# A change to a kernel

A Trainium2 kernel in Tile. Each change is traced through the code before it is run; then its result is given, and at the end why.

## The inputs

From the reference program:

~~~python
D_MODEL = 1024
BATCH = 1
SEQ = 512
DEPTH = 2
DEC_BATCH = 8
DEC_SEQ = 1
PAST_LEN = 4096
PAGE_SIZE = 128
N_EVEN = (DEPTH + 1) // 2
N_ODD = DEPTH // 2
CONV_W = 4
CHUNK = 64
EPS = 1e-6
GDN_HEADS = 8
GDN_DK = 128
GDN_DV = 128
GDN_KW = GDN_HEADS * GDN_DK
GDN_VW = GDN_HEADS * GDN_DV
GDN_CONV_DIM = 2 * GDN_KW + GDN_VW
GLA_HEADS = 4
GLA_DK = D_MODEL // 2 // GLA_HEADS
GLA_DV = D_MODEL // GLA_HEADS
GLA_KW = GLA_HEADS * GLA_DK
GLA_VW = GLA_HEADS * GLA_DV
GLA_RANK = 16
GLA_TAU = 16.0
SSD_DI = 2 * D_MODEL
SSD_P = 64
SSD_HEADS = SSD_DI // SSD_P
SSD_N = 128
SSD_G = 4
SSD_CONV_DIM = SSD_DI + 2 * SSD_G * SSD_N
EVEN_SPLITS = (GDN_KW, GDN_KW, GDN_VW, GDN_VW, GDN_HEADS, GDN_HEADS, GLA_KW, GLA_KW, GLA_VW, GLA_VW, GLA_RANK)
EVEN_IN = sum(EVEN_SPLITS)
EVEN_OUT = GDN_VW + GLA_VW
ODD_SPLITS = (SSD_DI, SSD_CONV_DIM, SSD_HEADS)
ODD_IN = sum(ODD_SPLITS)
kernel_name = 'hybrid_gdn_gla_ssd_decode_step'
_first_inputs = setup_inputs
~~~

The reference program's inputs, by name, type and shape:

~~~text
x_prompt: float32 [1, 512, 1024]
x_sample: float32 [8, 1, 1024]
state_gdn_conv: float32 [1, 8, 3, 3072]
state_gdn: float32 [1, 8, 8, 128, 128]
state_gla: float32 [1, 8, 4, 128, 256]
state_ssd_conv: float32 [1, 8, 3, 3072]
state_ssd: float32 [1, 8, 32, 64, 128]
e_pre_g: float32 [1, 1024]
e_post_g: float32 [1, 1024]
e_w_in: float32 [1, 1024, 7200]
e_conv_w: float32 [1, 4, 3072]
e_conv_b: float32 [1, 3072]
gdn_a_log: float32 [1, 8]
gdn_dt_bias: float32 [1, 8]
gdn_norm_g: float32 [1, 128]
gla_w_lr: float32 [1, 16, 512]
gla_b_lr: float32 [1, 512]
gla_norm_g: float32 [1, 256]
e_w_out: float32 [1, 2048, 1024]
o_pre_g: float32 [1, 1024]
o_post_g: float32 [1, 1024]
o_w_in: float32 [1, 1024, 5152]
ssd_conv_w: float32 [1, 4, 3072]
ssd_conv_b: float32 [1, 3072]
ssd_dt_bias: float32 [1, 32]
ssd_a_log: float32 [1, 32]
ssd_d: float32 [1, 32]
ssd_norm_g: float32 [1, 2048]
o_w_out: float32 [1, 2048, 1024]
~~~

## The kernel

This version passes the check below. Parts that the changes do not touch are left out, as marked.

~~~python
from contextlib import ExitStack
import concourse.bass as bass
import concourse.tile as tile
from concourse import mybir
from concourse._compat import with_exitstack
from concourse.masks import make_identity
F32 = mybir.dt.float32
F32R = mybir.dt.float32r
BF16 = mybir.dt.bfloat16
U8 = mybir.dt.uint8
AF = mybir.ActivationFunctionType
ALU = mybir.AluOpType
MULT, ADD, SUB, MIN, MAX, POW = ALU.mult, ALU.add, ALU.subtract, ALU.min, ALU.max, ALU.pow
P = 128
D = 1024
NK = D // P
TP = 512
NS = 8
T = TP + NS
HALF = (slice(0, 256), slice(256, T))
GROUPS = ((0, 1), (2, 3, 4))
C = 128
NC = TP // C
EPS = 1e-6
GH = 8
LH = 4
SH = 32
SG = 4
E_K, E_V, E_GG, E_B, E_A = 1024, 2048, 3072, 4096, 4104
E_LQ, E_LK, E_LV, E_LG, E_LR = 4112, 4624, 5136, 6160, 7184
O_X, O_B, O_C, O_DT = 2048, 4096, 4608, 5120
DKS = float(128 ** -0.5)
POOL_SPLIT = ((0, 8), (5, 8), (3, 8), (0, 8))
NXR = 2
PSET = ()
HEADN = 2
HEADT = ("dec", 2)
BG = 5
WARM = 17
AT = (2, 4, 6, 6, 7)
WEN = "dp"
STAGE = ("st", 4)
FINE = 0
SLOW = (3, 4)
SQD = ((0, 0), (1, 0), (2, 0), (3, 0))
SHARE = ((0, 0),(1,0), (2, 0), (3, 0), (4, 0)), ((0, 0), (2, 0))
LAST = (5, {7: ("dec", 2), 6: ("st",), 5: ("mix",)}), (4, {7: ("dec", 2), 6: ("st",)})
ALIAS = {}
# ... lines 49 to 93 left out
):
# ... lines 95 to 97 left out
    cst = ctx.enter_context(tc.tile_pool(name="cst", bufs=1))
    wrk = ctx.enter_context(tc.tile_pool(name="wrk", bufs=1))
    drm = ctx.enter_context(tc.tile_pool(name="drm", bufs=1, space=bass.MemoryType.DRAM))
    psm = ctx.enter_context(tc.tile_pool(name="psm", bufs=1, space=bass.MemoryType.PSUM))
    BUFS = {
# ... lines 103 to 105 left out
    npo = [0]
    phase = [0]
    PBUFS = {"pj": 2, "po": 1, "pf": 1, "pr": 2, "px": 1, "ps": 1}
    uid = [0]
    def sb(shape, dt=F32, tag="f1"):
        uid[0] += 1
        return wrk.tile(shape, dt, name=f"{tag}_{uid[0]}", tag=tag, bufs=BUFS[tag])
    def const(shape, name, dt=F32):
        return cst.tile(shape, dt, name=name)
    def bank(tag):
        uid[0] += 1
        if tag == "ps" and phase[0] == 2:
            tag = "pr"
        if tag == "pc":
            tag = "ps"
        if tag == "po":
            tag = ("po", "pf")[npo[0] % 2 if phase[0] < 2 else 0]
            npo[0] += 1
        return psm.tile([P, 512], F32, name=f"{tag}_{uid[0]}", tag=tag, bufs=PBUFS[tag])
    def scratch(shape, name):
        return drm.tile(shape, F32, name=name)
    def c4(ap):
        return ap.rearrange("p (c t) -> p c t", c=NC)
    def bc3(ap, n):
        return ap.unsqueeze(2).to_broadcast([ap.shape[0], ap.shape[1], n])
    def tt(eng, out, a, b, op):
        eng.tensor_tensor(out, a, b, op=op)
    def stt(out, a, s, b, op0, op1):
        dve.scalar_tensor_tensor(out, a, s, b, op0=op0, op1=op1)
    def chunk(c):
        return slice(c * C, (c + 1) * C)
    def chunk_sums(out, src):
        for c in range(NC):
            dve.tensor_tensor_scan(out[:, chunk(c)], ones[0:src.shape[0], :], src[:, chunk(c)], 0.0, op0=MULT, op1=ADD)
    def load_rows(main, extra, tags, between=None):
        rows = []
        for i in range(NC + 1):
            if i == 2 and between:
                between()
            src = main[i * P:(i + 1) * P, :] if i < NC else extra
            rows.append([])
            for q in range(2):
                xt = sb([P, TP], tag=tags[2 * i + q])[0:src.shape[0], :]
                dma(xt, src[:, q * TP:(q + 1) * TP])
                rows[i].append(xt)
        return rows
    def load_w(w, row0, col0):
        raw = sb([P, NK, P], tag="raw")
        dma(raw, w[row0:row0 + D, col0:col0 + P].rearrange("(k p) c -> p k c", p=P))
        return raw
    def xblock(rows, i, k):
        return rows[i][k // 4][:, (k % 4) * P:(k % 4 + 1) * P]
# ... lines 158 to 172 left out
    def early():
        dma(grow, e_pre_g[0].rearrange("(t f) -> t f", f=P))
        first.append(load_w(e_w_in[0], 0, E_K))
    xrow = load_rows(x_prompt[0], x_sample[:, 0, :], ["kq"] * 8 + ["ap"] * 2, early)
    wsm = sb([P, NK, P], tag="raw")
# ... lines 178 to 197 left out
    def load_wk(w, ks, col0):
        raw = sb([P, NK, P], tag="raw")
        for h in range(2):
            src = w[ks[4 * h] * P:(ks[4 * h] + 4) * P, col0:col0 + P]
            dma(raw[:, 4 * h:4 * h + 4], src.rearrange("(k p) c -> p k c", p=P))
        return raw
# ... lines 204 to 208 left out
    PJ = ["pj", "pj"]
    def split_w(raw, tag="w", parts=1, fine=None):
        out = []
        for r in range(parts):
# ... lines 213 to 216 left out
            if fine:
                for k, eng in ((slice(0, 4), fine[0]), (slice(4, 8), fine[1])):
                    act.activation(wh[:, k], rv[:, k], AF.Copy)
                    norms.append(eng.tensor_tensor(wl[:, k], rv[:, k], wh[:, k].bitcast(F32), op=SUB))
                return [(wh[:, k, :], wl[:, k, :]) for k in range(NK)]
            act.activation(wh, rv, AF.Copy)
            n_, m_ = POOL_SPLIT[3 if phase[0] == 0 and bg else phase[0]]
            m_ = m_ * n // NK if (nsplit[0] % 10 in PSET if PSET and phase[0] == 2 else n_ and nsplit[0] % n_ == n_ - 1) else 0
            for eng, k in ((dve, slice(0, n - m_)), (pool, slice(n - m_, n))):
                if k.start < k.stop:
# ... lines 227 to 230 left out
    def project_half(wts, rhs, b):
        ps = bank(PJ[npj[0] % len(PJ)])[:, 0:HALF[b].stop - HALF[b].start]
        npj[0] += 1
        for k in range(NK):
            uh, ul = rhs[k]
            wh, wl = wts[k]
            pe.matmul(ps, wh, uh[b], start=(k == 0), stop=False)
            pe.matmul(ps, wh, ul[b], start=False, stop=False)
            i0 = pe.matmul(ps, wl, uh[b], start=False, stop=(k == NK - 1))
        lastmm[:] = [i0.ins]
        return ps
    def project(wts, rhs):
        return [project_half(wts, rhs, b) for b in range(2)]
    def split_tile(tag):
        if tag == "u":
            return sb([P, 256], F32R, tag="ua"), sb([P, T - 256], F32R, tag="ub")
        t = sb([P, T], F32R, tag=tag)
        return t[:, HALF[0]], t[:, HALF[1]]
    def tick():
        for _ in range(BG):
            if bg and next(bg[0], None) is None:
                bg.pop(0)
    def drain():
        while bg:
            if next(bg[0], None) is None:
                bg.pop(0)
    later = []
    def run_later():
        for s in later:
            s[0] -= 1
        for s in [s for s in later if s[0] <= 0]:
            later.remove(s)
            with tc.issue_after(lastmm[0]):
                s[1]()
    def proj(w, col0, rhs, row0=0):
        tick()
        r = project(split_w(load_w(w, row0, col0)), rhs)
        run_later()
        return r
    def hsl(ap, b):
        return ap[:, HALF[b]]
    def rsqrt_cols(out, ssum, scale, eps):
        pool.tensor_scalar(out, ssum, scale, eps, op0=MULT, op1=ADD)
        return pool.tensor_tensor(out, out, nhalf[0:out.shape[0], 0:out.shape[1]], op=POW)
    def norm_turn(rows, out, gain, tags, shared=False):
# ... lines 276 to 278 left out
        def scales(c):
            n = P if c < NC else NS
            for q in range(2):
                if shared and q == 0:
                    junk = sb([P, TP], BF16, tag="dec")
                    dve.scalar_tensor_tensor(junk[0:n, :], rows[c][q], 1.0 / D, rows[c][q], op0=MULT, op1=MULT, accum_out=ss[0:n, c, q:q + 1])
                elif (c, q) in SQD:
                    dve.scalar_tensor_tensor(out[c][q], rows[c][q], 1.0 / D, rows[c][q], op0=MULT, op1=MULT, accum_out=ss[0:n, c, q:q + 1])
                else:
                    junk = sb([P, TP], BF16, tag="jk")
                    act.activation(junk[0:n, :], rows[c][q], AF.Square, scale=1.0 / 32.0, accum_out=ss[0:n, c, q:q + 1])
            if shared and c in SLOW:
                tt(pool, rs[0:n, c:c + 1], ss[0:n, c, 0:1], ss[0:n, c, 1:2], ADD)
                pool.tensor_scalar(rs[0:n, c:c + 1], rs[0:n, c:c + 1], 1.0, EPS, op0=MULT, op1=ADD)
            else:
                stt(rs[0:n, c:c + 1], ss[0:n, c, 0:1], EPS, ss[0:n, c, 1:2], ADD, ADD)
            norms.append(pool.tensor_tensor(rs[0:n, c:c + 1], rs[0:n, c:c + 1], nhalf[0:n, 0:1], op=POW))
        def half(b, between={}):
            for c in GROUPS[b]:
                if not (shared and b):
                    scales(c)
            for q in range(2):
                for c in GROUPS[b]:
                    dve.tensor_scalar(out[c][q], rows[c][q], rs[0:rows[c][q].shape[0], c:c + 1], None, op0=MULT)
            for k in range(NK):
# ... lines 304 to 306 left out
                    pe.transpose(ps[:, i * P:i * P + n], xblock(out, c, k), ident[0:n, 0:n])
                pv = ps[:, 0:HALF[b].stop - HALF[b].start]
                uh, ul = u[k]
                i1 = act.activation(uh[b], pv, AF.Copy, scale=gain(k))
                i2 = dve.scalar_tensor_tensor(ul[b], pv, gain(k), uh[b].bitcast(F32), op0=MULT, op1=SUB)
                for f in between.get(k, ()):
                    with tc.issue_after(i1.ins), tc.issue_after(i2.ins):
                        f()
        return u, half, scales
    u0, half, scales = norm_turn(xrow, xrow, lambda k: gpre[:, k:k + 1], ["u"] * NK, True)
    wts = [split_w(first[0], fine=(dve, pool))]
    between = {k: [] for k in range(NK)}
    for k, f in zip(AT, (lambda: wts.append(split_w(wsm, fine=WE)), lambda: scales(2), lambda: scales(3), lambda: scales(4), lambda: half(1))):
        between[k].append(f)
    WE = {"pp": (pool, pool), "dp": (dve, pool), "dd": (dve, dve), "pd": (pool, dve)}[WEN]
    half(0, between)
    xrs = [const([P, 3 + T], f"xr{i}") for i in range(NXR)]
    for xr in xrs:
        pool.memset(xr[:, 0:3], 0.0)
    xri = [0]
    sm = sb([P, T], tag="smt")
    for b in range(2):
        for i, dst in ((0, xrs[0][:, 3:3 + T]), (1, sm)):
            ph = project_half(wts[i], u0, b)
            i1 = act.activation(hsl(dst, b), ph, AF.Copy)
    start = ExitStack()
    start.enter_context(tc.issue_after(lastmm[0]))
    start.enter_context(tc.issue_after(i1.ins))
    vps = bank("pr")
    for j, n in ((2, nv), (0, 120), (1, 120)):
        pe.transpose(vps[:, j * P:j * P + n], vrow[j][0:n, :], ident[0:n, 0:n])
    vcol = const([P, nv], "vcol")
    act.activation(vcol, vps[:, 2 * P:2 * P + nv], AF.Copy)
    vhalf = const([P, nv], "vhalf")
    act.activation(vhalf, vps[:, 2 * P:2 * P + nv], AF.Copy, scale=0.5)
    cvw = [const([P, 120], f"cvw{j}") for j in range(2)]
    for j in range(2):
        act.activation(cvw[j], vps[:, j * P:j * P + 120], AF.Copy, scale=0.5)
    start.close()
    def vec(nm, i=0, half=False):
        t = vhalf if half else vcol
        return t[:, voff[nm] + i:voff[nm] + i + 1]
    last1 = const([P, P], "last1")
    pool.memset(last1, 0.0)
    pool.affine_select(last1, last1, pattern=[[0, P]], compare_op=ALU.not_equal, fill=1.0,
                       base=-(P - 1), channel_multiplier=1)
    tri1 = const([P, P], "tri1")
    pool.memset(tri1, 1.0)
    pool.affine_select(tri1, tri1, pattern=[[1, P]], compare_op=ALU.is_ge, fill=0.0,
                       base=0, channel_multiplier=-1)
    tri = tri1.unsqueeze(1).to_broadcast([P, NC, P])
    tri8 = const([P, P], "tri8", U8)
    with tc.issue_after(norms[-1].ins):
        pool.tensor_copy(tri8, tri1)
    gsc = const([P, 4], "gsc")
    pool.memset(gsc, 0.0)
    dma(gsc[32:40, 0:1], gdn_dt_bias.rearrange("o h -> h o"))
    dma(gsc[32:40, 1:2], gdn_a_log.rearrange("o h -> h o"))
    dma(gsc[0:32, 2:3], ssd_dt_bias.rearrange("o h -> h o"))
    dma(gsc[0:32, 3:4], ssd_a_log.rearrange("o h -> h o"))
    drow = const([P, SH], "drow")
    dma(drow, ssd_d.to_broadcast([P, SH]))
    dcol = const([P, 16], "dcol")
    for hh in range(2):
        pool.tensor_copy(dcol[hh * 64:(hh + 1) * 64, :], drow[hh * 64:(hh + 1) * 64, hh:SH:2])
    def conv_history(state, cw, name):
        hp = sb([P, 24, NS], tag="hp")
        for g in range(3):
            rows = sb([24, D], tag="st")
            dma(rows, state[0, :, :, g * D:(g + 1) * D].rearrange("b i f -> (b i) f"))
            ps = bank("ps")
            for t in range(8):
                pe.transpose(ps[:, t * 24:(t + 1) * 24], rows[:, t * P:(t + 1) * P], ident[0:24, 0:24])
            pv = ps[:, 0:192].rearrange("p (t b i) -> p t b i", t=8, b=NS)
            dst = hp[:, g * 8:(g + 1) * 8, :]
            tmp = sb([P, 8, NS], tag="sms")
            for i in range(3):
                w = bc3(cw[:, i * 24 + g * 8:i * 24 + (g + 1) * 8], NS)
                if i == 0:
                    tt(dve, dst, pv[:, :, :, 0], w, MULT)
                else:
                    tt(dve, tmp, pv[:, :, :, i], w, MULT)
                    tt(dve, dst, dst, tmp, ADD)
        tt(pool, hp, hp, bc3(cw[:, 96:120], NS), ADD)
        return hp
    def conv(halves, j, cw, hp, tail, dst):
        xr = xrs[xri[0] % NXR]
        xri[0] += 1
        a = bank("pf") if phase[0] == 2 else sb([P, TP], tag="f1")
        for b in range(2) if halves else ():
            act.activation(hsl(xr[:, 3:3 + T], b), halves[b], AF.Copy)
        act.activation(a, xr[:, 3:3 + TP], AF.Identity, scale=cw[:, 72 + j:73 + j], bias=cw[:, 96 + j:97 + j])
        act.activation(tail[:, :, j], halves[1][:, 253:264] if halves else xr[:, TP:TP + 11], AF.Copy)
        for i in range(3):
            stt(a, xr[:, i:i + TP], cw[:, i * 24 + j:i * 24 + j + 1], a, MULT, ADD)
        th = sb([P, TP], tag="f1")
        act.activation(th, a, AF.Tanh)
        stt(dst[:, 0:TP], th, 1.0, a, ADD, MULT)
    def conv_samples(tail, cw, hp, j0, n, step, dst):
        js = slice(j0, j0 + step * (n - 1) + 1, step)
        a = sb([P, n, NS], tag="sms")
        tt(pool, a, tail[:, 3:11, js].rearrange("p b j -> p j b"), bc3(cw[:, 72:96][:, js], NS), MULT)
        tt(pool, a, a, hp[:, js, :], ADD)
        th = sb([P, n, NS], tag="sms")
        act.activation(th, a, AF.Tanh)
        tt(pool, th, th, a, MULT)
        tt(pool, dst, th, a, ADD)
    def conv_states(tail, hist, out_p, out_s):
        dma(out_s[0, :, 0:2, :], hist[0, :, 1:3, :])
        for c0, n in ((0, 3), (3, 4), (7, 4)):
            ps = bank("ps")
            pe.transpose(ps[0:n * 24, 0:P], tail[:, c0:c0 + n].rearrange("p c t -> p (c t)"), ident)
            rows = sb([n * 24, P], tag="row")
            act.activation(rows, ps[0:n * 24, 0:P], AF.Copy)
            if c0 == 0:
                dma(out_p[0, 0].rearrange("c (t f) -> (c t) f", f=P), rows)
            else:
                for c in range(n):
                    dma(out_s[0, c0 - 3 + c, 2, :].rearrange("(t f) -> t f", f=P), rows[c * 24:(c + 1) * 24, :])
    def gate(halves, g=None):
        g = g or sb([P, T], tag="vg")
        th = sb([P, T], tag="f1")
        for b in range(2) if halves else ():
            act.activation(hsl(g, b), halves[b], AF.Copy)
        act.activation(th, g, AF.Tanh, scale=0.5)
        stt(g, th, 1.0, g, ADD, MULT)
        return g
    def conv_gate(w, cols, rhs, j, cw, hp, tail, dst, last):
        if not last:
            conv(proj(w, cols[0], rhs), j, cw, hp, tail, dst)
            return gate(proj(w, cols[1], rhs))
        tick()
        wts = [split_w(load_w(w, 0, c)) for c in cols]
        into = xrs[xri[0] % NXR][:, 3:3 + T], sb([P, T], tag="vg")
        for b in range(2):
            for i in range(2):
                ph = project_half(wts[i], rhs, b)
                act.activation(hsl(into[i], b), ph, AF.Copy)
        conv(None, j, cw, hp, tail, dst)
        return gate(None, into[1])
    def log_sigmoid(z_, tag):
        e_ = sb([P, T], tag=tag)
        w_ = sb([P, T], tag=tag)
        stt(e_, z_, -1.0, z_, MULT, MIN)
        act.activation(e_, e_, AF.Exp)
        dve.tensor_scalar(w_, e_, 1.0, None, op0=ADD)
        stt(e_, w_, -1.0, e_, ADD, SUB)
        act.activation(w_, w_, AF.Ln)
        tt(pool, w_, w_, e_, SUB)
        stt(z_, z_, 0.0, w_, MIN, SUB)
    wlr = sb([P, TP], tag="c2")
    pool.memset(wlr, 0.0)
    dma(wlr[64:80, :], gla_w_lr[0])
    zg = sb([P, T], tag="dec")
    dve.tensor_scalar(zg, sm, gsc[:, 0:1], -1.0, op0=ADD, op1=MULT)
    log_sigmoid(zg, "dec")
    ea = const([P, 1], "ea")
    with tc.issue_after(i1.ins):
        act.activation(ea, gsc[:, 1:2], AF.Exp)
    dve.tensor_scalar(zg, zg, ea, None, op0=MULT)
    smg = sb([P, T], tag="ch")
    act.activation(smg, sm, AF.Copy)
    chunk_sums(smg[32:40, 0:TP], zg[32:40, 0:TP])
    gdr = scratch([GH, TP], "gdr")
    dma(gdr, smg[32:40, 0:TP])
    sdr = scratch([2, GH, NS], "sdr")
    dma(sdr[0], sm[0:8, TP:T])
    dma(sdr[1], zg[32:40, TP:T])
    sbc = sb([P, 2, GH, NS], tag="c5")
    dma(sbc, sdr.unsqueeze(0).to_broadcast([P, 2, GH, NS]))
    ps = bank("pr")
    for c in range(NC):
        pe.transpose(ps[:, chunk(c)], smg[:, chunk(c)], ident)
    gcol = const([P, NC, GH], "gcol")
    beta = const([P, NC, GH], "beta")
    act.activation(gcol, c4(ps)[:, :, 32:40], AF.Copy)
    act.activation(beta, c4(ps)[:, :, 0:8], AF.Exp, scale=-1.0)
    dve.tensor_scalar(beta, beta, 1.0, None, op0=ADD)
    dve.reciprocal(beta, beta)
    ps = bank("pr")
    pe.matmul(ps[:, 0:32], last1, gcol.rearrange("p c h -> p (c h)"), start=True, stop=True)
    glast = const([P, NC, GH], "glast")
    kdc = const([P, NC, GH], "kdc")
    neg = const([P, NC, GH], "neg")
    pv = ps[:, 0:32].rearrange("p (c h) -> p c h", c=NC)
    act.activation(glast, pv, AF.Exp)
    tt(dve, kdc, pv, gcol, SUB)
    act.activation(kdc, kdc, AF.Exp)
    act.activation(neg, gcol, AF.Exp)
    dve.tensor_scalar(neg, neg, -1.0, None, op0=MULT)
    sbeta = const([P, GH, NS], "sbeta")
    seg = const([P, GH, NS], "seg")
    act.activation(sbeta, sbc[:, 0], AF.Exp, scale=-1.0)
    dve.tensor_scalar(sbeta, sbeta, 1.0, None, op0=ADD)
    dve.reciprocal(sbeta, sbeta)
    act.activation(seg, sbc[:, 1], AF.Exp)
    with tc.issue_after(lastmm[0]), tc.issue_after(i1.ins):
        hpe = conv_history(state_gdn_conv, cvw[0], "hpe")
    taile = sb([P, 11, 24], tag="tail")
    odr = scratch([16, P, TP], "odr")
    kept = {}
    osm = sb([P, 16, NS], tag="c5")
    ccol = const([P, NC, GH], "ccol")
    sqk = const([P, NC, GH], "sqk")
    oeps = const([P, NC, GH], "oeps")
    skq = sb([P, GH, NS, 2], tag="c5")
    svg = sb([P, 2, GH, NS], tag="c5")
    udr = scratch([GH, NC, 4, 32, 32], "udr")
    mdr = scratch([GH, NC, 4, 32, 32], "mdr")
    kq, am, eg = {}, {}, {}
    def gdn_matrices(h):
# ... lines 518 to 521 left out
        act.activation(dm, dm, AF.Relu)
        act.activation(dm, dm, AF.Exp, scale=-1.0)
        pool.affine_select(dm, dm, pattern=[[0, NC], [1, C]], compare_op=ALU.is_ge, fill=0.0,
                           base=0, channel_multiplier=-1)
        act.activation(rb, rb, AF.Exp)
        k_, q_ = kq[h]
        qsq = sb([P, TP], tag="pre")
        act.activation(qsq, q_[:, 0:TP], AF.Square)
        pq = bank("px")
        for c in range(NC):
# ... lines 532 to 539 left out
        for c in range(NC):
            pe.matmul(pk[:, chunk(c)], k_[:, chunk(c)], k_[:, chunk(c)], start=True, stop=True)
        for c in range(NC):
            dve.scalar_tensor_tensor(junk, pk[:, chunk(c)], 1.0, ident, op0=MULT, op1=MULT, accum_out=ssk[:, c:c + 1])
# ... lines 544 to 552 left out
        for c in range(NC):
            pe.matmul(pk[:, chunk(c)], k_[:, chunk(c)], q_[:, chunk(c)], start=True, stop=True)
        tt(dve, pm, c4(pk), dm, MULT)
        tt(dve, q_[:, 0:TP], q_[:, 0:TP], rb, MULT)
        am[h] = um, pm
    def gdn_qk(h):
        kq[h] = sb([P, T], tag="kq"), sb([P, T], tag="kq")
        for m, col in ((0, E_K), (1, 0)):
            conv(proj(e_w_in[0], col + h * P, u0) if h + m else None, (8 if m == 0 else 0) + h, cvw[0], hpe, taile, kq[h][m])
        gdn_matrices(h)
# ... lines 563 to 578 left out
    def gdn_inverse(h):
# ... lines 580 to 594 left out
        for a, b in tops:
            act.activation(y[b, :, left], ps[b, :, left], AF.Copy, scale=-1.0)
        ps = bank("px")[:, 0:256].rearrange("p (c t) -> p c t", c=NC)
        for c in range(NC):
# ... lines 599 to 610 left out
        y = sb([P, NC, 64], tag="inv")
        act.activation(y[hi], ps[hi], AF.Copy, scale=-1.0)
        ps = bank("px")[:, 0:256].rearrange("p (c t) -> p c t", c=NC)
        for c in range(NC):
# ... lines 615 to 618 left out
    def gdn_chain(heads):
        kds, vss, pos, sos, ss = [], [], [], [], [None] * len(heads)
        for h, vT, g in heads:
            ps = bank("pr")
            for c in range(NC):
                pe.transpose(ps[:, chunk(c)], kq[h][0][:, chunk(c)], ident)
            kds.append(sb([P, NC, C], tag="ch"))
            tt(dve, kds[-1], c4(ps), bc3(kdc[:, :, h], C), MULT)
            ps = bank("pr")
            for c in range(NC):
                pe.transpose(ps[:, chunk(c)], vT[:, chunk(c)], ident)
            vss.append(sb([P, NC, C], tag="ch"))
            tt(dve, vss[-1], c4(ps), bc3(sqk[:, :, h], C), MULT)
            pos.append(bank("po"))
            sos.append(sb([P, NC], tag="smc"))
        for c in range(NC):
            cs = chunk(c)
# ... lines 636 to 641 left out
            for i, (h, vT, g) in enumerate(heads):
                pu = bank("pr")
                pe.matmul(pu[:, 0:C], am[h][0][:, c, :], vss[i][:, c, :], start=True, stop=True)
                us.append(sb([P, C], tag="u1"))
                act.activation(us[i], pu[:, 0:C], AF.Copy, scale=ccol[:, c, h:h + 1])
            for i, (h, vT, g) in enumerate(heads):
                pd = bank("pr")
# ... lines 649 to 669 left out
            of = sb([P, T], tag="of")
# ... lines 671 to 693 left out
        kn = sb([P, 4, NS], tag="sms")
        tt(dve, kn, kv, rk[:, 0], MULT)
        er = sb([P, 4, NS], tag="sms")
        tt(dve, er, seg[:, hs], rk[:, 0], MULT)
        oo = sb([P, 4, NS], tag="sms")
        kqw = skq[:, hs].rearrange("p h b m -> p (h b m)")
        for h in range(h0, h0 + 4):
            j = h - h0
            w0 = min(16 * j, 32)
            st = sb([P, NS, C], tag="st")
            dma(st, state_gdn[0, :, h].rearrange("b d e -> d b e"))
            ps = bank("ps")
            for b in range(NS):
                r = slice(b % 4 * 32, b % 4 * 32 + 32)
                pe.matmul(ps[r, b // 4 * C:b // 4 * C + C], kqw[:, w0:w0 + 32], st[:, b, :], start=True, stop=True)
            rows = sb([P, 256], tag="row")
            act.activation(rows, ps[:, 0:256], AF.Copy)
            ps = bank("ps")
            for r in range(2):
                pe.transpose(ps[:, r * P:(r + 1) * P], rows[:, r * P:(r + 1) * P], ident)
            pv = ps[:, 16 * j - w0:16 * j - w0 + 272].rearrange("p (b x) -> p b x", x=34)[:, :, 0:2]
            eb = seg[:, h, :]
            uu = sb([P, NS], tag="sms")
            tt(dve, uu, pv[:, :, 0], er[:, j], MULT)
            tt(dve, uu, svg[:, 0, h], uu, SUB)
            tt(dve, uu, uu, sbeta[:, h, :], MULT)
            t2 = sb([P, NS], tag="sms")
            tt(dve, oo[:, j], pv[:, :, 1], eb, MULT)
            tt(pool, t2, rk[:, 2, j], uu, MULT)
            tt(pool, oo[:, j], oo[:, j], t2, ADD)
            ps = bank("ps")
            pe.transpose(ps[0:NS, 0:P], uu, ident)
            ur = sb([NS, 256], tag="row")
            act.activation(ur[:, 0:P], ps[0:NS, 0:P], AF.Copy)
            ud = scratch([NS, P], f"ud{h}")
            dma(ud, ur[:, 0:P])
            ubc = sb([P, NS, C], tag="sb")
            dma(ubc, ud.unsqueeze(0).to_broadcast([P, NS, C]))
            tt(pool, st, st, bc3(eb, C), MULT)
            tt(dve, ubc, ubc, bc3(kn[:, j], C), MULT)
            tt(dve, st, st, ubc, ADD)
            dma(gdn_s[0, :, h].rearrange("b d e -> d b e"), st)
        tt(pool, sq[:, 0], oo, oo, MULT)
        ps = bank("ps")
        pe.matmul(ps[:, 0:n], ones, sq[:, 0].rearrange("p h b -> p (h b)"), start=True, stop=True)
        rr = sb([P, n], tag="sms")
        stt(rr, ps[:, 0:n], 1.0 / 128.0, rk[:, 1].rearrange("p h b -> p (h b)"), MULT, ADD)
        tt(pool, rr, rr, nhalf[:, 0:n], POW)
        tt(pool, oo, oo, rr.rearrange("p (h b) -> p h b", h=4), MULT)
        stt(osm[:, hs], oo, vec("gdng", 0, True), svg[:, 1, hs], MULT, MULT)
    def gla_decay(h):
        la = sb([P, T], tag="dec")
        for b in range(2):
            ps = bank("px")
            pv = ps[:, 0:HALF[b].stop - HALF[b].start]
            pe.matmul(pv, wlr[:, h * P:(h + 1) * P], hsl(sm, b), start=True, stop=True)
            act.activation(hsl(la, b), pv, AF.Identity, bias=vec("glab", h))
        log_sigmoid(la, "dec")
        dve.tensor_scalar(la, la, 1.0 / 16.0, None, op0=MULT)
        b_ = sb([P, TP], tag="dec")
        chunk_sums(b_, la[:, 0:TP])
        mid = c4(b_)[:, :, 63:64]
        e1 = sb([P, T], tag="dec")
        e2 = sb([P, T], tag="dec")
        tt(dve, c4(e2[:, 0:TP]), c4(b_), mid.to_broadcast([P, NC, C]), SUB)
        act.activation(e1[:, 0:TP], e2[:, 0:TP], AF.Exp)
        act.activation(e2[:, 0:TP], e2[:, 0:TP], AF.Exp, scale=-1.0)
        pool.memset(e1[:, TP:T], 1.0)
        pool.memset(e2[:, TP:T], 1.0)
        em = sb([P, NC], tag="smc")
        al = sb([P, NC], tag="smc")
        el = sb([P, NC], tag="smc")
        act.activation(em, c4(b_)[:, :, 63], AF.Exp)
        act.activation(al, c4(b_)[:, :, 127], AF.Exp)
        pool.tensor_copy(el, c4(e1[:, 0:TP])[:, :, 127])
        las = sb([P, NS], tag="smc")
        act.activation(las, la[:, TP:T], AF.Exp)
        return e1, e2, em, al, el, las
    def gla_head(h, dec):
        e1, e2, em, al, el, las = dec
        sg = sb([P, 6, NS], tag="sg")
        vtok = []
        for s in range(2):
            v_ = sb([P, T], tag="vg")
            hv = proj(e_w_in[0], E_LV + h * 256 + s * P, u0)
            for b in range(2):
                act.activation(hsl(v_, b), hv[b], AF.Copy)
            pool.tensor_copy(sg[:, 2 + s], v_[:, TP:T])
            ps = bank("pr")
            for c in range(NC):
                pe.transpose(ps[:, chunk(c)], v_[:, chunk(c)], ident)
            vk = sb([P, NC, C], tag="ch")
            act.activation(vk, c4(ps), AF.Copy)
            vtok.append(vk)
        q_ = sb([P, T], tag="kqg")
        k_ = sb([P, T], tag="kqg")
        hv = proj(e_w_in[0], E_LQ + h * P, u0)
        for b in range(2):
            act.activation(hsl(q_, b), hv[b], AF.Copy, scale=DKS)
        tt(dve, q_, q_, e1, MULT)
        hv = proj(e_w_in[0], E_LK + h * P, u0)
        for b in range(2):
            act.activation(hsl(k_, b), hv[b], AF.Copy)
        tt(dve, k_, k_, e2, MULT)
        pool.tensor_copy(sg[:, 0], q_[:, TP:T])
        pool.tensor_copy(sg[:, 1], k_[:, TP:T])
        ps = bank("pr")
        for c in range(NC):
            pe.transpose(ps[:, chunk(c)], k_[:, chunk(c)], ident)
        kt = sb([P, NC, C], tag="ch")
        act.activation(kt, c4(ps), AF.Copy)
        ps = bank("pr")
        for c in range(NC):
            pe.matmul(ps[:, chunk(c)], k_[:, chunk(c)], q_[:, chunk(c)], start=True, stop=True)
        pm = sb([P, NC, C], tag="ch")
        pool.memset(pm, 0.0)
        dve.copy_predicated(pm, tri8.unsqueeze(1).to_broadcast([P, NC, P]), c4(ps))
        so = sb([P, NC], tag="smc")
        s_ = None
        pos = []
        for c in range(NC):
            cs = chunk(c)
            if c % 2 == 0:
                pos.append(bank("po"))
            po = pos[-1][:, (c % 2) * 256:(c % 2) * 256 + 256]
            if c:
                sp = sb([P, 256], tag="sp")
                act.activation(sp, s_, AF.Copy, scale=em[:, c:c + 1])
            pd = bank("pr")
            for s in range(2):
                es = slice(s * P, (s + 1) * P)
                pe.matmul(pd[:, es], kt[:, c, :], vtok[s][:, c, :], start=True, stop=True)
            sn = sb([P, 256], tag="s2")
            act.activation(sn, pd[:, 0:256], AF.Copy, scale=el[:, c:c + 1])
            if c:
                stt(sn, s_, al[:, c:c + 1], sn, MULT, ADD)
            for s in range(2):
                es = slice(s * P, (s + 1) * P)
                pe.matmul(po[:, es], pm[:, c, :], vtok[s][:, c, :], start=True, stop=(c == 0))
                if c:
                    pe.matmul(po[:, es], q_[:, cs], sp[:, es], start=False, stop=True)
            s_ = sn
            junk = sb([P, 256], BF16, tag="jk")
            act.activation(junk, po, AF.Square, accum_out=so[:, c:c + 1])
        dma(gla_p[0, 0, h], s_)
        r = sb([P, NC], tag="smc")
        rsqrt_cols(r, so, 1.0 / 256.0, EPS)
        on = [sb([P, NC, C], tag="ch") for _ in range(2)]
        for g in range(2):
            for s in range(2):
                tt(dve, on[s][:, 2 * g:2 * g + 2, :], pos[g].rearrange("p (c s e) -> p c s e", c=2, s=2)[:, :, s, :],
                   bc3(r[:, 2 * g:2 * g + 2], C), MULT)
        for s in range(2):
            g = gate(proj(e_w_in[0], E_LG + h * 256 + s * P, u0))
            pool.tensor_copy(sg[:, 4 + s], g[:, TP:T])
            pt = bank("pr")
            for c in range(NC):
                pe.transpose(pt[:, chunk(c)], on[s][:, c, :], ident)
            of = sb([P, T], tag="of")[:, 0:TP]
            stt(of, pt, vec("glag", s, True), g[:, 0:TP], MULT, MULT)
            dma(odr[8 + 2 * h + s], of)
        ps = bank("ps")
        for s in range(2):
            pe.transpose(ps[0:NS, s * P:(s + 1) * P], sg[:, 2 + s], ident)
        vr = sb([NS, 256], tag="row")
        act.activation(vr, ps[0:NS, 0:256], AF.Copy)
        vd = scratch([NS, 256], f"vd{h}")
        dma(vd, vr)
        qs = sb([P, 2, NS], tag="sms")
        tt(pool, qs[:, 0], sg[:, 0], las, MULT)
        tt(pool, qs[:, 1], sg[:, 0], sg[:, 1], MULT)
        ps = bank("ps")
        pe.matmul(ps[:, 0:NS], ones, qs[:, 1], start=True, stop=True)
        qk = sb([P, NS], tag="sms")
        act.activation(qk, ps[:, 0:NS], AF.Copy)
        pq = bank("ps")
        for hb in range(2):
            b0 = hb * 4
            st = sb([P, 4, 256], tag="st")
            dma(st, state_gla[0, b0:b0 + 4, h].rearrange("b d e -> d b e"))
            for b in range(4):
                pe.matmul(pq[b * 32:b * 32 + 32, hb * 256:hb * 256 + 256],
                          qs[:, 0, b0 + b:b0 + b + 1].to_broadcast([P, 32]), st[:, b, :], start=True, stop=True)
            vb = sb([P, 4, 256], tag="sb")
            dma(vb, vd[b0:b0 + 4].unsqueeze(0).to_broadcast([P, 4, 256]))
            for b in range(4):
                act.activation(st[:, b, :], st[:, b, :], AF.Copy, scale=las[:, b0 + b:b0 + b + 1])
                stt(st[:, b, :], vb[:, b, :], sg[:, 1, b0 + b:b0 + b + 1], st[:, b, :], MULT, ADD)
            dma(gla_s[0, b0:b0 + 4, h].rearrange("b d e -> d b e"), st)
# ... lines 883 to 891 left out
        tt(pool, os_, os_, qv, ADD)
        later.append([3, lambda: gla_sample_norm(h, os_, sg)])
    def gla_sample_norm(h, os_, sg):
        sq = sb([P, 2, NS], tag="sms")
        tt(pool, sq, os_, os_, MULT)
        ps = bank("ps")
        for s in range(2):
            pe.matmul(ps[:, 0:NS], ones, sq[:, s, :], start=(s == 0), stop=(s == 1))
        rr = sb([P, NS], tag="sms")
        dve.tensor_scalar(rr, ps[:, 0:NS], 1.0 / 256.0, EPS, op0=MULT, op1=ADD)
        tt(pool, rr, rr, nhalf[:, 0:NS], POW)
        tt(pool, os_, os_, rr.unsqueeze(1).to_broadcast([P, 2, NS]), MULT)
        tt(pool, os_, os_, sg[:, 4:6], MULT)
        tt(pool, osm[:, 8 + 2 * h:10 + 2 * h], os_, bc3(vhalf[:, voff["glag"]:voff["glag"] + 2], NS), MULT)
    def gdn_pair(h0):
        heads = []
        for h in (h0, h0 + 1):
            vT = sb([P, T], tag="vg")
            g = conv_gate(e_w_in[0], (E_V + h * P, E_GG + h * P), u0, 16 + h, cvw[0], hpe, taile, vT, h == GH - 1)
            pool.tensor_copy(svg[:, 1, h], g[:, TP:T])
            heads.append((h, vT, g))
        gdn_chain(heads)
    def gdn_front(w):
        for h in range(4 * w, 4 * w + 4):
            if h == 4 * w + 2:
                dec = gla_decay(2 * w)
            gdn_qk(h)
        bg.append(gdn_blocks(4 * w))
        gla_head(2 * w, dec)
        drain()
    gdn_front(0)
    dec = gla_decay(1)
    for h in range(4):
        later.append([3 + h // 2, lambda h=h: gdn_inverse(h)])
    gla_head(1, dec)
    hpo = [conv_history(state_ssd_conv, cvw[1], "hpo")]
# ... lines 928 to 932 left out
    for h in range(4, 8):
        later.append([1 + h // 2, lambda h=h: gdn_inverse(h)])
    gla_head(3, dec)
    gdn_pair(4)
    gdn_pair(6)
    lastsp = []
    def load_rhs(dr, smp, ks, tags, stage, m):
        rhs = [(split_tile(tags[j][0]), split_tile(tags[j][1])) for j in range(NK)]
        for b in range(2):
            n = HALF[b].stop - HALF[b].start
            for j in range(0, NK, m):
                k = ks[j]
                if k in kept:
                    for i in range(m) if b else ():
                        pool.tensor_copy(kept[k + i][:, TP:T], smp[:, k + i, :])
                    xs = [hsl(kept[k + i], b) for i in range(m)]
                else:
                    x_ = sb([P, m, 256 + NS], tag=stage)
# ... lines 951 to 954 left out
                for i in range(m):
                    uh, ul = rhs[j + i]
                    i1 = act.activation(uh[b], xs[i], AF.Copy)
                    i2 = (pool if i % 2 else dve).tensor_tensor(ul[b], xs[i], uh[b].bitcast(F32), op=SUB)
        lastsp[:] = [i1.ins, i2.ins]
        for k in ks:
            kept.pop(k, None)
        return rhs
    def out_project(w, dr, smp, ks, gname, rtags, ptags, mid, side, add, ltags, share, last, done):
# ... lines 964 to 969 left out
        for i, b in [(i, b) for b in range(2) for i in range(2)] + [(i, b) for i in range(2, NK) for b in range(2)]:
            if b == 0:
                wts[i] = split_w(load_wk(w, ks[0], i * P), fine=(dve, pool) if i < FINE else None)
                part.append([t.bitcast(F32) for t in split_tile(ptags[i])])
            act.activation(part[i][b], project_half(wts[i], rhs, b), AF.Copy)
        rhs = load_rhs(dr, smp, ks[1], rtags[1], "dec", 2)
# ... lines 976 to 979 left out
        def column_sums(ps, at, src, b):
            for c in GROUPS[b]:
                n = P if c < NC else NS
                pe.matmul(ps[0:n, at + c:at + c + 1], src[:, c * P:c * P + n], ones[:, 0:1], start=True, stop=True)
        def parts_of(b):
            return ((P, slice(2 * b, 2 * b + 2)), (NS, slice(NC, NC + 1)))[0:1 + b]
        for i, b in [(i, b) for i in range(NK - late) for b in range(2)] + [(i, b) for b in range(2) for i in range(NK - late, NK)]:
# ... lines 987 to 991 left out
            if i % 4 == 0:
                for c in GROUPS[b]:
                    obs[c] = bank(("po", "po", "pr", "pr", "ps")[c])
            hv = project_half(wts[i], rhs, b)
            if i == 1 and b == 1:
                with tc.issue_after(lastmm[0]), tc.issue_after(lastsp[0]):
                    side()
            o = part[i][b]
            tt(dve, o, o, hv, ADD)
            act.activation(hsl(sqs[i], b), o, AF.Square)
            act.activation(hsl(ogs[i], b), o, AF.Copy, scale=vec(gname, i))
            for c in GROUPS[b]:
                n = P if c < NC else NS
                pe.transpose(obs[c][0:n, (i % 4) * P:(i % 4 + 1) * P], ogs[i][:, c * P:c * P + n], ident)
            if 0 < i < NK - late and b == 1:
                tt(pool, acc, acc, sqs[i], ADD)
            elif NK - late <= i < NK - 1:
                tt(pool, hsl(acc, b), hsl(acc, b), hsl(sqs[i], b), ADD)
            if i == 3:
                for c in GROUPS[b]:
# ... lines 1012 to 1020 left out
            if i == NK - 1:
# ... lines 1022 to 1026 left out
                for q in range(2):
                    for c in GROUPS[b]:
                        n = P if c < NC else NS
                        if (c, q) in share:
                            act.activation(low[c], low[c], AF.Copy, scale=rs[0:n, c:c + 1])
                            tt(pool, rows[c][0], low[c], rows[c][0], ADD)
                        else:
# ... lines 1034 to 1036 left out
    def next_layer(b, rows, low):
        for c in GROUPS[b]:
            n = P if c < NC else NS
            nrm[c][0] = low[c]
            for q in range(2):
                dma(hdr[c * P:c * P + n, q * TP:(q + 1) * TP], rows[c][q])
        turn(b, rows)
    RT = ["pre"] * 3 + ["inv"] * 4 + ["of"] * 3
    nrm = [[None, None] for c in range(NC + 1)]
    turns = []
    def turn(b, rows):
        if not turns:
            for c in range(NC + 1):
                n = P if c < NC else NS
                nrm[c][1] = sb([P, TP], tag="ap")[0:n, :]
            turns.append(norm_turn(rows, nrm, lambda k: vec("opre", k), ["u"] * (NK - 1) + ["smt"]))
        turns[0][1](b)
    def after_gdn():
        gdn_samples(4)
    phase[0] = 1
    out_project(e_w_out[0], odr, osm, ((0, 1, 2, 3, 8, 9, 10, 11), (12, 13, 14, 15, 4, 5, 6, 7)), "epost",
                ([("u", "u")] * NK, [("kq", "ap")] * 4 + [("vg", "vg")] * 4), ["kq"] * 4 + ["ap"] * 4,
                after_gdn, lambda: conv_states(taile, state_gdn_conv, gdn_conv_p, gdn_conv_s),
                lambda: load_rows(x_prompt[0], x_sample[:, 0, :], RT),                ["kq"] * 4 + ["of"], SHARE[0], LAST[0], next_layer)
    u1 = turns[0][0]
    PJ.append("px")
    phase[0] = 2
    hpo = hpo[0]
    nsplit[0] = HEADN
    wsm1 = sb([P, NK, P], tag="raw")
# ... lines 1067 to 1071 left out
    for b in range(2):
        for i in range(3):
            ph = project_half(wts[i], u1, b)
            if i == 0:
                dve.tensor_scalar(hsl(z2, b), ph, gsc[:, 2:3], -1.0, op0=ADD, op1=MULT)
            else:
                act.activation(hsl(xrs[(xri[0] + i - 1) % NXR][:, 3:3 + T], b), ph, AF.Copy)
    log_sigmoid(z2, "pre")
    sd = sb([P, T], tag="ch")
    ea1 = const([P, 1], "ea1")
    with tc.issue_after(i1.ins):
        act.activation(ea1, gsc[:, 3:4], AF.Exp)
    pool.memset(sd, 0.0)
# ... lines 1085 to 1118 left out
    def sample_norm(g):
# ... lines 1120 to 1124 left out
        sr = sb([P, 2, NS], tag="sms")
        dve.reduce_sum(sr, sq.rearrange("p g j b -> p g b j"), axis=mybir.AxisListType.X)
        ps = bank("ps")
        pe.matmul(ps[:, 0:16], ones, sr.rearrange("p g b -> p (g b)"), start=True, stop=True)
# ... lines 1129 to 1135 left out
    def ssd_group(g):
# ... lines 1137 to 1171 left out
        def sample_x(p):
            gs = slice(4 * g + 2 * p, 4 * g + 2 * p + 2)
            xs = sb([P, 2, NS], tag="sms")
            conv_samples(tailo, cvw[1], hpo, gs.start, 2, 1, xs)
            xd_ = xds[:, 2 * p:2 * p + 2]
            tt(pool, xd_, xs, sc2[:, 0, gs], MULT)
            tt(pool, xs, xs, bc3(dcol[:, gs], NS), MULT)
            xb = sb([P, 2, NS], tag="sms")
            tt(pool, xb, xd_, bcv.unsqueeze(1).to_broadcast([P, 2, NS]), MULT)
            tt(pool, ysm[:, gs], xs, xb, ADD)
        def sample_state(j):
# ... lines 1183 to 1186 left out
            for q in range(2):
                tt(pool, tmp[:, 4 * q:4 * q + 4], bcb[1][q], st[:, 4 * q:4 * q + 4], MULT)
            dve.reduce_sum(ysr[:, j], tmp, axis=mybir.AxisListType.X)
            tmp = sb([P, NS, P], tag="sb")
            for q in range(2):
                tt(pool, tmp[:, 4 * q:4 * q + 4], bcb[0][q], bc3(xds[:, j, 4 * q:4 * q + 4], P), MULT)
            for b in range(NS):
                act.activation(st[:, b], st[:, b], AF.Copy, scale=sc2[:, 1, pr, b:b + 1])
            tt(dve, st, st, tmp, ADD)
            dma(ssd_s[0, :, 2 * pr:2 * pr + 2].rearrange("b h p n -> (h p) b n"), st)
# ... lines 1197 to 1203 left out
        def samples(j):
            if g < SG - 1:
                sample_state(j)
            else:
                left.append(lambda: sample_state(j))
        yt, xd, gts = [], [], []
        for j in range(4):
# ... lines 1211 to 1214 left out
            pool.tensor_copy(zsm[:, pr], gt[:, TP:T])
            gts.append(gt)
            if j % 2 == 1:
                sample_x(j // 2)
# ... lines 1219 to 1227 left out
            for c in range(na):
                for hh in range(2):
                    act.activation(xdt[:, c, hh], px[:, c, hh], AF.Copy, scale=dtl[:, c, h0 + hh:h0 + hh + 1])
            if na < NC:
                tt(dve, xdt[:, na:], px[:, na:], dtl[:, na:, h0:h0 + 2].unsqueeze(3).to_broadcast([P, NC - na, 2, 64]), MULT)
            xd.append(sb([P, NC, P], tag="ap"))
            if j == 3:
                tt(dve, xd[j].rearrange("p c (h e) -> p c h e", h=2), px,
# ... lines 1236 to 1241 left out
            for hh in range(2):
                h = h0 + hh
                rb = sb([P, TP], tag="dec")
                rbs.append(rb)
                dma(rb, ldr[h:h + 1, :].to_broadcast([P, TP]))
                for c in range(NC):
                    act.activation(rb[:, chunk(c)], rb[:, chunk(c)], AF.Relu, scale=-1.0, bias=lamc[:, c, h:h + 1])
                act.activation(rb, rb, AF.Exp, scale=-1.0)
                tt(dve, c4(rb), c4(rb), cbm, MULT)
            for c in range(NC):
                for hh in range(2):
                    pe.matmul(po[hh * 64:hh * 64 + 64, chunk(c)], xdt[:, c, hh, :], rbs[hh][:, chunk(c)], start=True, stop=True)
            yt.append(sb([P, T], tag="of"))
            y = yt[j][:, 0:TP]
            stt(y, x_[:, 0:TP], dcol[:, pr:pr + 1], po, MULT, ADD)
# ... lines 1257 to 1261 left out
        for c in range(NC):
# ... lines 1263 to 1273 left out
            s_ = sn
            hs.append(sn)
        ps = bank("pr")
        for j in range(4):
# ... lines 1278 to 1323 left out
    def after_ssd():
        for f in left:
            f()
    def finish(b, rows, low):
        for c in GROUPS[b]:
            dst = y_prompt[0, c * P:(c + 1) * P, :] if c < NC else y_sample[:, 0, :]
            for q in range(2):
                dma(dst[:, q * TP:(q + 1) * TP], rows[c][q])
    phase[0] = 1
    out_project(o_w_out[0], ydr, ysm, (range(NK), range(NK, 2 * NK)), "opost",
                ([("u", "u")] * NK, [("kq", "ap")] * NK), ["vg"] * NK,
                after_ssd, lambda: conv_states(tailo, state_ssd_conv, ssd_conv_p, ssd_conv_s),
                lambda: load_rows(hdr[0:TP], hdr[TP:T], RT), ["vg"] * 4 + ["of"], SHARE[1], LAST[1], finish)
_INS = [
# ... lines 1338 to 1342 left out
_OUTS = [
# ... lines 1344 to 1347 left out
def kernel(**inputs):
    import numpy as _np
    import concourse.bacc as _bacc
    import concourse.tile as _tile
    from concourse import mybir as _mybir
    from concourse.bass_utils import run_bass_kernel_spmd as _run
    nc = _bacc.Bacc("TRN2", target_bir_lowering=False, num_devices=1, dynamic_dma_scratch_size=1024)
    arrays, args = {}, []
    for name in _INS:
        a = _np.ascontiguousarray(inputs[name])
        arrays[f"in_{name}_dram"] = a
        args.append(nc.dram_tensor(f"in_{name}_dram", a.shape, _mybir.dt.from_np(a.dtype), kind="ExternalInput").ap())
    for i, shape in enumerate(_OUTS):
        args.append(nc.dram_tensor(f"out_{i}_dram", shape, F32, kind="ExternalOutput").ap())
# ... lines 1362 to 1366 left out
~~~

## The check

Each version is built for the chip and then run in the instruction-level simulator with its race detector on. The run must end, and the outputs must be finite and agree with the reference within bounds. A version can fail by a data race, a semaphore race, a deadlock, NaN or inf, wrong values, a read of memory that it has not written, or a refusal by the build. The simulator fills memory that was never written with NaN and refuses most reads of bytes that still belong to an earlier tile. Tile gives a tile its slot at its first write; tiles of one tag take their slots in the order in which the code first writes them, while other ready work may be reordered; a deadlock over slots is found when the kernel is built. The race detector takes semaphore waits and drains, with what follows from them, as order. Queue order serves between TensorE's matmuls and transposes, except in the row-tile case below; on another engine it does not order a compute instruction's write after an earlier compute instruction's read, whatever the distance. It also counts as data races, when nothing orders them, two engines on one PSUM bank and 32-partition quadrant, reads included; two matmuls from different row tiles of one tiling mode into one bank and quadrant; and two Pool instructions in which different Q7 cores both read or both write the same 16 partitions, the cores being counted from each operand's start partition. A wait on an engine's compute instruction covers its earlier compute instructions. Most reads of SBUF or PSUM bytes last written under another tensor's name are refused, padding included.

## Change 1, to the kernel above

~~~diff
--- before.py
+++ after.py
@@ -389,18 +389,27 @@
                     tt(dve, dst, dst, tmp, ADD)
         tt(pool, hp, hp, bc3(cw[:, 96:120], NS), ADD)
         return hp
+    tanhs = []
+    def evict(out, halves, **kw):
+        for b in range(2):
+            i = act.activation(hsl(out, b), halves[b], AF.Copy, **kw)
+            while tanhs and b == 0:
+                tc.add_manual_dep(tanhs.pop(), i.ins.name, mybir.DependencyInfo(
+                    mybir.DependencyClass.NoSync, mybir.DependencyReason.DATA), reason="tanh behind the next copy")
     def conv(halves, j, cw, hp, tail, dst):
         xr = xrs[xri[0] % NXR]
         xri[0] += 1
         a = bank("pf") if phase[0] == 2 else sb([P, TP], tag="f1")
-        for b in range(2) if halves else ():
-            act.activation(hsl(xr[:, 3:3 + T], b), halves[b], AF.Copy)
+        if halves:
+            evict(xr[:, 3:3 + T], halves)
         act.activation(a, xr[:, 3:3 + TP], AF.Identity, scale=cw[:, 72 + j:73 + j], bias=cw[:, 96 + j:97 + j])
         act.activation(tail[:, :, j], halves[1][:, 253:264] if halves else xr[:, TP:TP + 11], AF.Copy)
         for i in range(3):
             stt(a, xr[:, i:i + TP], cw[:, i * 24 + j:i * 24 + j + 1], a, MULT, ADD)
         th = sb([P, TP], tag="f1")
-        act.activation(th, a, AF.Tanh)
+        i = act.activation(th, a, AF.Tanh)
+        if halves:
+            tanhs.append(i.ins)
         stt(dst[:, 0:TP], th, 1.0, a, ADD, MULT)
     def conv_samples(tail, cw, hp, j0, n, step, dst):
         js = slice(j0, j0 + step * (n - 1) + 1, step)
@@ -426,8 +435,8 @@
     def gate(halves, g=None):
         g = g or sb([P, T], tag="vg")
         th = sb([P, T], tag="f1")
-        for b in range(2) if halves else ():
-            act.activation(hsl(g, b), halves[b], AF.Copy)
+        if halves:
+            evict(g, halves)
         act.activation(th, g, AF.Tanh, scale=0.5)
         stt(g, th, 1.0, g, ADD, MULT)
         return g
@@ -776,8 +785,7 @@
         for s in range(2):
             v_ = sb([P, T], tag="vg")
             hv = proj(e_w_in[0], E_LV + h * 256 + s * P, u0)
-            for b in range(2):
-                act.activation(hsl(v_, b), hv[b], AF.Copy)
+            evict(v_, hv)
             pool.tensor_copy(sg[:, 2 + s], v_[:, TP:T])
             ps = bank("pr")
             for c in range(NC):
@@ -788,12 +796,10 @@
         q_ = sb([P, T], tag="kqg")
         k_ = sb([P, T], tag="kqg")
         hv = proj(e_w_in[0], E_LQ + h * P, u0)
-        for b in range(2):
-            act.activation(hsl(q_, b), hv[b], AF.Copy, scale=DKS)
+        evict(q_, hv, scale=DKS)
         tt(dve, q_, q_, e1, MULT)
         hv = proj(e_w_in[0], E_LK + h * P, u0)
-        for b in range(2):
-            act.activation(hsl(k_, b), hv[b], AF.Copy)
+        evict(k_, hv)
         tt(dve, k_, k_, e2, MULT)
         pool.tensor_copy(sg[:, 0], q_[:, TP:T])
         pool.tensor_copy(sg[:, 1], k_[:, TP:T])
~~~

### Trace

**Step 1. The hunks in order.**
- Hunk 1a adds the list `tanhs` and `evict(out, halves, **kw)`. It makes two ScalarE copies out of the projection's PSUM halves. After the copy for `b == 0`, each stored tanh gets a NoSync edge through `tc.add_manual_dep(tanhs.pop(), i.ins.name, ...)`.
- Hunk 1b alters `conv`: the copies into `xr[:, 3:3 + T]` go through `evict`, and the tanh is appended when `halves` is given. It touches `xrs[0..1]`, tag `f1`, the `pf` bank in phase 2, and `dst`.
- Hunk 2 alters `gate`: the copies into `g` (tag `vg`) go through `evict`.
- Hunk 3 alters `gla_head`: the copies into `v_` (tag `vg`).
- Hunk 4 alters `gla_head`: the copies into `q_` and `k_` (tag `kqg`), with `scale=DKS` passed on for `q_`.
- No shapes, bank tags, buffer counts or semaphores are altered.

**Step 2. Are the copies themselves still the same?**
`evict` issues `act.activation(hsl(out, b), halves[b], AF.Copy, **kw)` for b = 0 and 1. In `conv`, `out` is `xr[:, 3:3 + T]`, 520 columns wide. `HALF[0]` gives 0:256 and `HALF[1]` gives 256:520, as before. The `scale=DKS` reaches both halves through `kw`. In `conv`, `i` is the loop variable of the three `stt` and is then rebound to the tanh, so `i.ins` is the tanh instruction. ScalarE reads PSUM and writes SBUF, which the Trainium skill allows. Values are unchanged.

**Step 3. What does the edge mean?**
The call is `add_manual_dep(from_inst, to_inst.name, ...)` with the tanh as the first argument and the later copy named second. The reason string is "tanh behind the next copy", so the first instruction is made to depend on the named one. The opposite reading would order a tanh before a copy traced later on the same queue, and the list and the `pop` would then have little purpose. Under the stated direction, an earlier-traced instruction waits for a later-traced one. The question at every site is therefore whether that copy already depends, directly or through slot order, on something behind the tanh.

**Step 4. First trips: `gdn_qk` into `gdn_qk`.**
For h = 0, m = 0 the projection is `None`, so nothing is stored. For h = 0, m = 1 `halves` is given; its tanh is stored. The next `evict` is the one in `gdn_qk(1)`, m = 0. It writes the other `xr` buffer, since `xri` alternates over `NXR = 2`. That buffer's earlier readers are the affine pass, the tail copy and the `stt` taps of the conv two back. All of them come before a tanh, none behind one.

The copy reads a `pj` bank. Two `pj` banks are freed by the previous pair of copies and the tail read `halves[1][:, 253:264]`, none of which waits for the tanh. The copy takes no pool slot of its own, because `xr` is from `cst`.

Tag `f1` is written a, th, a, th. The next `a` is written after the next copy, and the delayed `th` also follows that copy, so the two agree. `dst` is tag `kq`, which the copy does not need. On the printed lines this site has no cycle. What `gdn_matrices` does in its omitted lines is not seen.

**Step 5. Middle trips: `gdn_qk(3)` into `gla_head`.**
The tanh of h = 3, m = 1 waits for the first copy into `v_`, tag `vg`. The delayed tanh feeds `kq[3][1]`, tag `kq`. The printed lines put no `vg` tile between the two, so this edge closes as harmless. The next stored list is empty until another conv, so the `q_`, `k_` and gate copies in `gla_head` find nothing to pop.

**Step 6. `conv_gate` with `last` false: is there a cycle through `vg`?**
`gdn_pair(4)` is printed. For h = 4 it runs `vT = sb([P, T], tag="vg")` and then `conv_gate(..., vT, h == GH - 1)`, with `last` False. This runs:
1. `conv(proj(w, cols[0], rhs), j, cw, hp, tail, dst)` with `dst = vT`. `halves` is given, so the tanh is stored.
2. Inside it, `stt(dst[:, 0:TP], th, 1.0, a, ADD, MULT)` is the first write of `vT`. No earlier line of `conv` or `conv_gate` writes `dst`, and the `tile()` call itself takes no slot.
3. `gate(proj(w, cols[1], rhs))`: `g = g or sb([P, T], tag="vg")`, then `evict(g, halves)`. The b = 0 copy is the first write of `g`, also tag `vg`, and it pops the stored tanh.

The order relations follow:
- The `stt` into `vT` reads `th`, so it is after the tanh.
- The tanh is after the copy into `g`, by the new edge.
- The copy into `g` is the first write of a `vg` tile that the code writes after `vT`. Tiles of one tag are first written in code order, so this copy is after the `stt` into `vT`.

That is `stt(vT)` → copy(`g`) → tanh → `stt(vT)`, a closed ring. The buffer count of `vg` (omitted) does not open it: even with a free slot, `g` may not take its slot before `vT` has taken its own. No instruction of the three can be scheduled first.

**Step 7. Could another line write `vT` earlier or spare the edge?**
`run_later` inside `proj` runs stored closures such as `gdn_inverse(h)`, none of which receives `vT`. `tick` advances `gdn_blocks`, omitted, but `vT` is local to `gdn_pair` and goes only to `conv_gate` and `gdn_chain`, after both writes. Could another `evict` pop this tanh before the gate's? Between the conv and the gate there is only `proj(w, cols[1], rhs)`, which calls no `evict` itself. So the pair is as step 6 has it. Only h = 7 takes the `last` branch with `conv(None, ...)` and escapes; h = 4, 5 and 6 are all hit.

**Step 8. The remaining places.**
In `ssd_group` the conv and gate calls are partly omitted, so nothing is concluded there. Data order is otherwise still guarded by Tile's tracking: a NoSync edge removes no wait, so no race or stale read arises from the hunks.

**Step 9. Weighing.**
The ring over tag `vg` in `gdn_pair` is fixed by traced order and does not depend on timing. It would be met while the kernel is built, before any value is computed. The one remaining doubt is the edge's direction, which the reason string and the code's purpose settle towards the tanh waiting. The forecast is that the build will find a deadlock over slots: the first write of `vT` behind its tanh, the tanh behind the copy into `g`, and that copy behind `vT`'s first write.

Verdict before the run: it deadlocks (chance of passing: 12 in 100).

### Result

The version deadlocked.

~~~text
DeadlockException: Deadlock detected!
Tile pj_477_2913 (needed by I-2914, InstMatmult from kernel.py::237) is waiting for a slot of tag 'pj' of pool 'psm' (bufs=2); all of that tag's slots are held by pj_469_2849, pj_470_2874.
Tile raw_573_3352 (needed by I-3353, InstDMACopy from kernel.py::154) is waiting for a slot of tag 'raw' of pool 'wrk' (bufs=2); all of that tag's slots are held by raw_558_3221, raw_565_3288.
Tile w_560_3224 (needed by I-3226, InstTensorTensor from kernel.py::132) is waiting for a slot of tag 'w' of pool 'wrk' (bufs=5); all of that tag's slots are held by w_475_2909, w_476_2910, w_485_2987, w_486_2988, w_559_3223.
If the tiles on a line above must be live at the same time, raise bufs= for their tag or give some of them another tag.
  line 1368, in kernel: with _tile.TileContext(nc, schedule_with_timeline_sim=True) as tc:
~~~

## Trying a fix

Step 6 found this ring: `pj_469_2849` and `pj_470_2874` are a gate's halves, awaiting the copies into `g`, so `pj_477_2913` starves; `raw` and `w` back up behind it. A repair can give `dst` its `vg` slot ahead of the tanh; `conv` serves every caller.

~~~diff
--- before.py
+++ after.py
@@ -402,4 +402,5 @@
         a = bank("pf") if phase[0] == 2 else sb([P, TP], tag="f1")
         if halves:
+            dve.memset(dst[:, 0:1], 0.0)
             evict(xr[:, 3:3 + T], halves)
         act.activation(a, xr[:, 3:3 + TP], AF.Identity, scale=cw[:, 72 + j:73 + j], bias=cw[:, 96 + j:97 + j])
~~~

The one-column memset becomes the first write of `dst` and depends on no tanh, so `g` may take its slot next and the tanh can follow the copy. The later `stt` overwrites that column in Tile's order, leaving values alone. Slots of `kq` and `vg` are claimed earlier. The main doubt is the left-out part of `ssd_group`, where a copy may need a `px` bank behind a delayed tanh. Passing is somewhat likelier than not. Chance of passing: 66 in 100.

The patched version passed the check.

The pass confirms that an early first write of `dst` opens the ring with every edge on the tanh kept. It does not show that the memset is needed for tiles of tag `kq`, and the patched version was not run on a chip. The price is one more VectorE write per `conv` with `halves`, and a slot claimed before the tanh. Calling the banks a gate's halves was inferred from tile numbers.

## Why change 1 failed

The rule that decides the case is given with the check: tiles of one tag are first written in the order in which the code writes them. Before the change the same writes stood in the same order, but no edge held the tanh, so `vT` could be written first. Larger `bufs` for `pj`, `raw` or `w` would not break the ring (not run).

On a chip. The build stops while the instructions are being ordered, so no program exists and nothing reaches a chip.

The trace in hindsight. Steps 3 and 6 decided it, and they hold. Recounted, `last` is true only for h = 7, so h = 4, 5 and 6 take the ring. Heads 0 to 3 likely would too, but their pairs are not in the printed lines, so which pair stuck is not shown.

The result settles step 3's doubt: a ring needs the first argument of `add_manual_dep` to wait on the named instruction. It also agrees with step 6's remark that the buffer count of `vg` does not matter, since `vg` is not among the full tags. In the patched version every edge stays and only the first write of `dst` moves, which fits the same reading. Step 8's open place, `ssd_group`, built and ran with the edges in force.

To carry over. When an added scheduling edge makes an earlier instruction wait for a later one, list the tiles first written by the earlier one or by what waits for it, and those first written by the later one or by what it waits for. If one of each shares a tag and the code writes the first before the second, the first-write order closes a ring whatever `bufs` is.
